# A change to a kernel

A Trainium2 kernel in Tile. Each change is traced through the code before it is run; then its result is given, and at the end why.

## The inputs

From the reference program:

~~~python
D_MODEL = 1024
BATCH = 1
SEQ = 1024
DEPTH = 1
N_META = 16
CHUNK = 128
META_PAD = (-N_META) % CHUNK
RET_HEADS = 8
RET_DK = 64
RET_DV = 128
RET_QK_W = RET_HEADS * RET_DK
RET_V_W = RET_HEADS * RET_DV
MLA_HEADS = 8
MLA_Q_RANK = 384
MLA_KV_RANK = 256
MLA_NOPE = 64
MLA_ROPE = 32
MLA_DV = 64
MLA_QK = MLA_NOPE + MLA_ROPE
D_FF = ((-(-8 * D_MODEL // 3) + 255) // 256) * 256
ROPE_BASE = 10000.0
RMS_EPS = 1e-6
GN_EPS = 1e-5
SPLIT_SIZES = (RET_QK_W, RET_QK_W, RET_V_W, RET_V_W, MLA_Q_RANK, MLA_KV_RANK, MLA_ROPE, D_MODEL, D_MODEL)
SPLIT_IDX = tuple(int(s) for s in np.cumsum(SPLIT_SIZES)[:-1])
D_IN = int(sum(SPLIT_SIZES))
kernel_name = "hybrid_retention_mla_gated_encoder"
_drawn_inputs = setup_inputs
def setup_inputs(seed: int = 0) -> dict:
    key = jax.random.key(seed)
    ks = jax.random.split(key, 24)
    f32 = jnp.float32
    def nrm(k, shape, fan_in):
        return jax.random.normal(k, shape, f32) * (fan_in ** -0.5)
    def gain(k, shape):
        return 1.0 + 0.02 * jax.random.normal(k, shape, f32)
    h_idx = jnp.arange(RET_HEADS, dtype=f32)
    gamma = 1.0 - 2.0 ** (-5.0 - h_idx)
    decay_base = jnp.log(-jnp.log(gamma))
    return {
        'x': jax.random.normal(ks[0], (BATCH, SEQ, D_MODEL), f32),
        'meta_tokens': jax.random.normal(ks[1], (N_META, D_MODEL), f32),
        'norm_mix_w': gain(ks[2], (DEPTH, D_MODEL)),
        'w_in': nrm(ks[3], (DEPTH, D_MODEL, D_IN), D_MODEL),
        'ret_decay_fwd': decay_base[None] + 0.05 * jax.random.normal(ks[4], (DEPTH, RET_HEADS), f32),
        'ret_decay_bwd': decay_base[None] + 0.05 * jax.random.normal(ks[5], (DEPTH, RET_HEADS), f32),
        'ret_gn_w': gain(ks[6], (DEPTH, RET_V_W)),
        'w_ret_out': nrm(ks[7], (DEPTH, RET_V_W, D_MODEL), RET_V_W),
        'mla_q_norm_w': gain(ks[8], (DEPTH, MLA_Q_RANK)),
        'w_uq': nrm(ks[9], (DEPTH, MLA_Q_RANK, MLA_HEADS * MLA_QK), MLA_Q_RANK),
        'mla_kv_norm_w': gain(ks[10], (DEPTH, MLA_KV_RANK)),
        'w_uk': nrm(ks[11], (DEPTH, MLA_KV_RANK, MLA_HEADS * MLA_NOPE), MLA_KV_RANK),
        'w_uv': nrm(ks[12], (DEPTH, MLA_KV_RANK, MLA_HEADS * MLA_DV), MLA_KV_RANK),
        'w_mla_out': nrm(ks[13], (DEPTH, MLA_HEADS * MLA_DV, D_MODEL), MLA_HEADS * MLA_DV),
        'w_o': nrm(ks[14], (DEPTH, D_MODEL, D_MODEL), D_MODEL),
        'norm_ffn_w': gain(ks[15], (DEPTH, D_MODEL)),
        'w_ffn_gate': nrm(ks[16], (DEPTH, D_MODEL, D_FF), D_MODEL),
        'w_ffn_up': nrm(ks[17], (DEPTH, D_MODEL, D_FF), D_MODEL),
        'w_ffn_down': nrm(ks[18], (DEPTH, D_FF, D_MODEL), D_FF),
        'norm_final_w': gain(ks[19], (D_MODEL,)),
    }
def setup_inputs(seed=0):
    import zlib
    import numpy as np
    out = dict(_drawn_inputs(seed))
    spreads = {}
    factors = {'norm_mix_w': 3.718,
     'ret_gn_w': 7.971,
     'mla_q_norm_w': 8.0,
     'mla_kv_norm_w': 8.0,
     'norm_ffn_w': 12.805,
     'norm_final_w': 8.057}
    for name, (base, spread) in spreads.items():
        noise = np.random.default_rng([zlib.crc32(name.encode()), seed]).standard_normal(out[name].shape)
        drawn = base * np.exp(spread * noise) if base else spread * noise
        out[name] = __import__('jax').numpy.asarray(drawn.astype(out[name].dtype))
    for name, factor in factors.items():
        out[name] = (out[name] * factor).astype(out[name].dtype)
    return out
~~~

## The kernel

This version passes the check below. Parts that the changes do not touch are left out, as marked.

~~~python
from contextlib import ExitStack
import numpy as np
import concourse.bass as bass
import concourse.tile as tile
from concourse import mybir
from concourse.masks import make_identity
F32 = mybir.dt.float32
F32R = mybir.dt.float32r
AF = mybir.ActivationFunctionType
ALU = mybir.AluOpType
AX = mybir.AxisListType
PSUM = bass.MemoryType.PSUM
DRAM = bass.MemoryType.DRAM
P = 128
NS, NT, NO = 3, 3, 2
D = 1024
S = 1024
NM = 16
L = S + NM
H = 8
KT = D // P
NB = S // P
EPS = 1e-6
GN_EPS = 1e-5
RCH = ((0, 512), (512, 512))
NAMES = ("11", "t2", "t3", "n1", "21", "t4", "22")
BANK = {"11": "a", "t2": "b", "t3": "c", "n1": "d", "21": "a", "t4": "c", "22": "d"}
QCH = ((0, 384), (384, 384), (768, 256))
ACH = ((0, 384), (384, 384), (768, 272))
LINE = 16
DQ, DG, DL = 3, 3, 4
O_AT = ((6, 1), (6, 2), (6, 3), (7, 0), (7, 1), (7, 2))
C_MIX, C_FFN, C_FIN, C_GN, C_QN, C_KVN = 0, 8, 16, 24, 32, 35
NCOL = 37
def build(nc, tc, A, out):
    top = ExitStack()
    pe, act, dve, pool = nc.tensor, nc.scalar, nc.vector, nc.gpsimd
    count = [0]
    def mk(pl, shape, tag, dt=F32):
        count[0] += 1
        name = f"{tag}_{count[0]}"
        n = int(np.prod(shape[1:]))
        if n % LINE == 0:
            return pl.tile(list(shape), dt, tag=tag, name=name)
        t = pl.tile([shape[0], -(-n // LINE) * LINE], dt, tag=tag, name=name)[:, :n]
        return t if len(shape) == 2 else t.rearrange("p (a b) -> p a b", b=shape[2])
    def fill(pl, n):
        pool.memset(mk(pl, (P, n), "fill"), 0.0)
    def sb(ctx, name, bufs=1, side=None, space=None):
        kw = {"reuse_waits": "tile"}
        if side:
            kw["side"] = side
        if space is not None:
            kw["space"] = space
            if space == DRAM:
                kw = {"space": space}
        return ctx.enter_context(tc.tile_pool(name=name, bufs=bufs, **kw))
    load = nc.sync.dma_start
    store = nc.sync.dma_start
    def f(t):
        return t.bitcast(F32)
    cp = sb(top, "const")
    dram = sb(top, "scratch", space=DRAM)
    warm = mk(cp, (P, 1), "warm")
    pool.memset(warm, 0.0)
    act.activation(warm, warm, AF.Exp)
    ident = mk(cp, (P, P), "ident")
    make_identity(nc, ident)
    ones = mk(cp, (P, 1), "ones")
    pool.memset(ones, 1.0)
    eps_c = mk(cp, (P, 1), "eps")
    pool.memset(eps_c, EPS)
    gneps_c = mk(cp, (P, 1), "gneps")
    pool.memset(gneps_c, GN_EPS)
    cols = mk(cp, (P, NCOL), "cols")
    load(cols, A["cols"])
    rstd = mk(cp, (P, NB + 1), "rstd")
    rst2 = mk(cp, (P, NB + 1), "rst2")
    sq_c = mk(cp, (P, NB + 1), "sq_c")
    skv_c = mk(cp, (P, NB + 1), "skv_c")
    z_d = mk(dram, (4, 8, P, 512), "z_d")
    r_d = mk(dram, (KT, P, S), "r_d")
    s_d = mk(dram, (KT, P, S), "s_d")
    g_d = mk(dram, (KT, P, S), "g_d")
    rg_d = mk(dram, (H, P, S), "rg_d")
    v_d = mk(dram, (H, P, S), "v_d")
    vm_d = mk(dram, (H, NM, P), "vm_d")
    km_d = mk(dram, (2, NM, 256), "km_d")
    qk_d = mk(dram, (2, 4, P, S), "qk_d")
    t_d = mk(dram, (16, P, P), "t_d")
    cq_d = mk(dram, (3, 2, P, S), "cq_d")
    ckv_d = mk(dram, (2, 2, P, L), "ckv_d")
    o_d = mk(dram, (4, P, S), "o_d")
    l_d = mk(dram, (H, NB, P), "l_d")
    h_d = mk(dram, (KT, 2, P, 512), "h_d")
    f_d = mk(dram, (11, 7, P, 512), "f_d")
    def column(c):
        return cols[:, c : c + 1]
    def weights(pl, src, n, tag="w", rawpool=None):
        raw = mk(rawpool or pl, (P, n), tag + "r")
        load(raw, src)
        hi = mk(pl, (P, n), tag + "h", F32R)
        lo = mk(pl, (P, n), tag + "l", F32R)
        act.copy(hi, raw)
        dve.tensor_sub(lo, raw, f(hi))
        return hi, lo
    def mm3(ps, sh, sl, mh, ml, start, stop):
        pe.matmul(ps, sh, mh, start=start, stop=False)
        pe.matmul(ps, sh, ml, start=False, stop=False)
        pe.matmul(ps, sl, mh, start=False, stop=stop)
    def gemm(ps, w, xs, kt, lo, n):
        wh, wl = w
        for k in range(kt):
            ks = slice(k * P, (k + 1) * P)
            xh, xl = xs[k]
            mm3(ps, wh[:, ks], wl[:, ks], xh[:, lo : lo + n], xl[:, lo : lo + n], k == 0, k == kt - 1)
    def slot(pl, dt=F32):
        return mk(pl, (P, 512), "slot", dt)
    def split(t, ph, plo):
        hi, lo = slot(ph, F32R), slot(plo, F32R)
        act.copy(hi, t)
        dve.tensor_sub(lo, t, f(hi))
        return hi, lo
    def token_sums(ps, sq, lo, blocks):
        for b in blocks:
            n = P if b < NB else NM
            pe.matmul(ps[:n, b : b + 1], sq[:, b * P - lo : b * P - lo + n], ones, start=True, stop=True)
    def both(fn, blocks):
        fn(P, slice(blocks[0], min(blocks[-1] + 1, NB)))
        if blocks[-1] == NB:
            fn(NM, slice(NB, NB + 1))
    def spread(pspool, tag, dst, col, blocks, lo=0):
        for g in range(0, len(blocks), 4):
            bl = blocks[g : g + 4]
            ps = mk(pspool, (P, 512), tag)
            w = 0
            for b in bl:
                n = P if b < NB else NM
                pe.matmul(ps[:, w : w + n], col[:n, b : b + 1].broadcast_to([n, P]), ident[:n, :n], start=True, stop=True)
                w += n
            s0 = bl[0] * P - lo
            done = act.copy(dst[:, s0 : s0 + w], ps[:, :w])
        return done
    def seven(pools, srcs, blocks, meta=None):
        wr, ws, wh_, wl_, pm_ = pools
        nq = len(blocks)
        n = nq * P
        a11, a21, a22, a12 = [slot(wr)[:, :n] for _ in range(4)]
        for i, t in enumerate((a11, a21, a22, a12)):
            load(t, srcs[i])
        s1, s2 = [slot(ws)[:, :n] for _ in range(2)]
        pool.tensor_add(s1, a21, a22)
        pool.tensor_sub(s2, s1, a11)
        pool.tensor_sub(a21, a21, a11)
        side = {"11": a11, "t2": s2, "t3": a21, "n1": s1, "21": a12, "t4": a22, "22": s2}
        banks, w, begun = {}, {}, []
        def prod(b, qs=range(nq)):
            k = BANK[b]
            begins = k not in banks
            if begins:
                banks[k] = mk(pm_, (P, 512), "mm")
            ps = banks[k]
            if not len(qs):
                return ps
            if b not in w:
                if b == "22":
                    pool.tensor_sub(s2, s2, a12)
                hi, low = slot(wh_, F32R)[:, :n], slot(wl_, F32R)[:, :n]
                act.copy(hi, side[b])
                dve.tensor_sub(low, side[b], f(hi))
                w[b] = hi, low
            wh, wl = w[b]
            for q in qs:
                ks = slice(q * P, q * P + P)
                xh, xl = blocks[q][b]
                for i, (sw, sx) in enumerate(((wh, xh), (wh, xl), (wl, xh))):
                    pe.matmul(ps, sw[:, ks], sx, start=begins and q == qs[0] and i == 0,
                              stop=q == nq - 1 and i == 2, skip_group_check=True)
                if meta and b in meta[1]:
                    c, stat = meta[1][b]
                    for sw in (wh, wl):
                        pe.matmul(meta[0][:48, c : c + P], stat[q], sw[:, ks], start=not begun,
                                  stop=False, skip_group_check=True)
                        begun.append(1)
            return ps
        return prod
    def seven_out(prod, pl, post, rest=None):
        rest = rest or {}
        r = [rest.get(b, range(4)) for b in NAMES]
        e, v = slot(pl), slot(pl)
        act.copy(e, prod("11", r[0]))
        dve.tensor_add(e, prod("t2", r[1]), e)
        dve.tensor_add(v, prod("t3", r[2]), e)
        dve.tensor_sub(v, v, prod("n1", r[3]))
        post("22", v)
        post("11", prod("21"))
        t = slot(pl)
        dve.tensor_add(t, prod("t4"), e)
        post("21", t)
        dve.tensor_sub(e, e, prod("22"))
        post("12", e)
    def half(name):
        return slice(0, 512) if name[1] == "1" else slice(512, 1024)
    right, right2 = ExitStack(), ExitStack()
    edge = sb(top, "edge", side="right").tile([P, 8], F32, tag="edge", name="edge")
    pool.memset(edge, 0.0)
    with ExitStack() as c1:
        rfill = sb(right, "rfill", 1, side="right")
        fill(rfill, 32)
        mid = ExitStack()
        bta = sb(mid, "tokens_a", 4, side="right")
        mp = sb(mid, "misc", 1, side="right")
        btb = sb(c1, "tokens_b", 4)
        wr1, ws1 = sb(c1, "w1r", 5), sb(c1, "w1s", 2)
        wh1, wl1 = sb(c1, "w1h", 3), sb(c1, "w1l", 3)
        cr = sb(c1, "c1", 6)
        pm = sb(c1, "ps_mm", 4, space=PSUM)
        pc = sb(c1, "ps_core", 4, space=PSUM)
        w7 = (wr1, ws1, wh1, wl1, pm)
        rstd_b = mk(mp, (P, L), "rstd_b")
        um = mk(mp, (P, KT, 48), "um", F32R)
        umd = mk(mp, (P, 4, 48), "umd", F32R)
        places = [bta]
        def block(nm):
            pl = places[0] if nm in ("11", "t2") else btb
            return [mk(pl, (P, 512), t + nm, F32R) for t in "hl"]
        def bsplit(nm, t):
            hi, lo = block(nm)
            act.copy(hi, t)
            dve.tensor_sub(lo, t, f(hi))
            return hi, lo
        def bscale(nm, t, col):
            hi, lo = block(nm)
            act.mul(hi, t, col)
            dve.scalar_tensor_tensor(lo, t, col, f(hi), ALU.mult, ALU.subtract)
            return hi, lo
        def win(i):
            return [A["w_in"][i, b] for b in range(4)]
        def side_copy(name, t):
            if name != "11":
                return t
            g = slot(cr)
            act.copy(g, t)
            return g
        def rg_post(j):
            def post(name, t):
                store(rg_d[2 * j + int(name[0]) - 1, :, half(name)], side_copy(name, t))
            return post
        def rest_out(group, pl):
            for prod, e, post in group:
                dve.tensor_add(e, prod("t2"), e)
            vs = [slot(pl) for _ in group]
            for (prod, e, post), v in zip(group, vs):
                dve.tensor_sub(v, e, prod("n1"))
            for (prod, e, post), v in zip(group, vs):
                dve.tensor_add(v, prod("t3"), v)
                post("22", v)
            for prod, e, post in group:
                t = slot(pl)
                dve.tensor_add(t, prod("t4"), e)
                post("21", t)
            for prod, e, post in group:
                dve.tensor_sub(e, e, prod("22"))
                post("12", e)
        U = [{} for _ in range(4)]
        cc, a1 = ExitStack(), ExitStack()
        tb = sb(cc, "tables")
        hold = sb(a1, "hold", 3)
        with ExitStack() as c2:
            xp, wf, wb = sb(c2, "x", 16), sb(c2, "wfirst", 2), sb(c2, "wfirst_r", 3)
            def xload(k, c):
                t = slot(xp)
                load(t, A["xT"][k, :, c * 512 : c * 512 + 512])
                return t
            def col(k):
                return column(C_MIX + k)
            def wfirst(src, ph, plo):
                raw = slot(wr1)
                load(raw, src)
                return split(raw, ph, plo)
            def products(ps, w, b, q, begins):
                ks = slice(q * P, q * P + P)
                for i, (sw, sx) in enumerate(((w[0], U[q][b][0]), (w[0], U[q][b][1]), (w[1], U[q][b][0]))):
                    pe.matmul(ps, sw[:, ks], sx, start=begins and i == 0, stop=q == 3 and i == 2, skip_group_check=True)
            banks = [mk(pm, (P, 512), "mm") for _ in range(4)]
            x11, x21, wa11, es = [], [], [], []
            for i in range(4):
                x11.append(xload(2 * i, 0))
                wa11.append(wfirst(win(i)[0], wf if i == 3 else wh1, wf if i == 3 else wl1))
                U[i]["11"] = bscale("11", x11[i], col(2 * i))
                for q in range(i):
                    products(banks[i], wa11[i], "11", q, q == 0)
                for j in range(i + 1):
                    products(banks[j], wa11[j], "11", i, i == 0)
            for i in range(4):
                es.append(slot(hold if i < 3 else cr))
                act.copy(es[i], banks[i])
                x21.append(xload(2 * i + 1, 0))
                U[i]["21"] = bscale("21", x21[i], col(2 * i + 1))
            x12, x22, made = [], [], []
            def second(q):
                w1, w2 = col(2 * q), col(2 * q + 1)
                x12.append(xload(2 * q, 1))
                x22.append(xload(2 * q + 1, 1))
                dve.tensor_sub(x11[q], x11[q], x12[q])
                act.mul(x22[q], x22[q], w2)
                U[q]["n1"] = bscale("n1", x11[q], w1)
                dve.scalar_tensor_tensor(x11[q], x11[q], w1, x22[q], ALU.mult, ALU.add)
                hi, lo = U[q]["t2"] = block("t2")
                made[:] = act.copy(hi, x11[q]), dve.tensor_sub(lo, x11[q], f(hi))
            for i in range(4):
                w = wfirst(win(i)[3], wh1, wl1)
                for q in range(4):
                    products(banks[i], w, "21", q, False)
                rg_post(i)("11", banks[i])
                if i in (1, 2):
                    second(2 * i - 2)
                    second(2 * i - 1)
            xm = slot(cr)[:, : KT * NM].rearrange("p (k t) -> p k t", t=NM)
            load(xm, A["xm"].rearrange("p (k t) -> p k t", t=NM))
            dve.tensor_mul(xm, xm, cols[:, C_MIX : C_MIX + KT].unsqueeze(2).broadcast_to([P, KT, NM]))
            xd = slot(cr)[:, : 4 * NM].rearrange("p (k t) -> p k t", t=NM)
            x4 = xm.rearrange("p (q a) t -> p q a t", a=2)
            dve.tensor_sub(xd, x4[:, :, 1, :], x4[:, :, 0, :])
            for dst, src in ((um, xm), (umd, xd)):
                pool.memset(f(dst), 0.0)
                act.copy(dst[:, :, 0:NM], src)
                dve.tensor_sub(dst[:, :, 32:48], src, f(dst)[:, :, 0:NM])
            with tc.issue_after(made[0].ins), tc.issue_after(made[1].ins):
                for q in range(4):
                    dve.scalar_tensor_tensor(x12[q], x12[q], col(2 * q), x22[q], ALU.mult, ALU.subtract)
                    hi, lo = U[q]["t3"] = block("t3")
                    made[:] = act.copy(hi, x12[q]), dve.tensor_sub(lo, x12[q], f(hi))
            with tc.issue_after(made[0].ins), tc.issue_after(made[1].ins):
                for q in range(4):
                    dve.scalar_tensor_tensor(x21[q], x21[q], col(2 * q + 1), x11[q], ALU.mult, ALU.subtract)
                    U[q]["t4"] = bsplit("t4", x21[q])
                for q in range(4):
                    U[q]["22"] = bsplit("22", x22[q])
            rest_out([(seven(w7, win(0), U), es[0], rg_post(0)),
                      (seven((wb, wf, wh1, wl1, pc), win(1), U), es[1], rg_post(1))], cr)
        ume = [um[:, 2 * q, :] for q in range(4)]
        umo = [um[:, 2 * q + 1, :] for q in range(4)]
        umx = [umd[:, q, :] for q in range(4)]
        M1 = {"11": (0, ume), "21": (0, umo)}
        M2 = {"n1": (P, ume), "t4": (P, umx)}
        def meta_sum(ps, lo, n):
            t = slot(cr)[:NM, :n]
            act.copy(t, ps[32:48, lo : lo + n])
            dve.tensor_add(t, ps[0:NM, lo : lo + n], t)
            return t
        dec = mk(tb, (P, 2 * H), "dec")
        kwf, kwb, kwm, gch = [mk(tb, (P, H), t) for t in ("kwf", "kwb", "kwm", "gch")]
        rt = sb(a1, "rope")
        cosf, sinf = mk(rt, (P, S), "cosf"), mk(rt, (P, S), "sinf")
        tm = mk(rt, (NM, 2, 64), "tm")
        ss = [mk(rt, (P, 512), f"ss{c}") for c in range(2)]
        ssm = mk(rt, (P, NM), "ssm")
        xl, sr = sb(a1, "xl", 6), sb(a1, "swap", 3)
        load(cosf, A["cR"])
        load(sinf, A["sR"])
        load(tm, A["tR"].rearrange("t (a c) -> t a c", a=2))
        def squares(c):
            for k in range(KT):
                t = slot(xl)
                load(t, A["xT"][k, :, c * 512 : c * 512 + 512])
                if k == 0:
                    act.square(ss[c], t)
                else:
                    act.square(t, t)
                    pool.tensor_add(ss[c], ss[c], t)
        def input_norm():
            t = slot(xl)[:, : KT * NM]
            load(t, A["xm"])
            act.square(t, t)
            dve.tensor_reduce(ssm, t.rearrange("p (k t) -> p t k", t=NM), axis=AX.X, op=ALU.add)
            ps = mk(pc, (P, 512), "mm")
            for b in range(NB):
                pe.matmul(ps[:, b : b + 1], ss[b // 4][:, (b % 4) * P : (b % 4) * P + P], ones, start=True, stop=True)
            pe.matmul(ps[:NM, NB : NB + 1], ssm, ones, start=True, stop=True)
            def fin(n, bs):
                act.activation(rst2[:n, bs], ps[:n, bs], AF.Sqrt, bias=eps_c[:n], scale=1.0 / D)
                dve.reciprocal(rstd[:n, bs], rst2[:n, bs])
                dve.tensor_mul(rst2[:n, bs], rstd[:n, bs], rstd[:n, bs])
            both(fin, range(NB + 1))
            spread(pc, "mm", rstd_b, rstd, list(range(NB + 1)))
            for c in range(2):
                for t in (cosf, sinf):
                    dve.tensor_mul(t[:, c * 512 : c * 512 + 512], t[:, c * 512 : c * 512 + 512], rstd_b[:, c * 512 : c * 512 + 512])
        def decays():
            idx = slot(xl)
            load(idx, A["idx"][:, : 4 * P])
            idc = mk(rt, (P, 3), "idc")
            load(idc, A["idx"][:, 4 * P :])
            load(dec, A["dec"].broadcast_to([P, 2 * H]))
            act.activation(dec, dec, AF.Exp)
            dve.tensor_scalar(dec, dec, -1.0, None, ALU.mult)
            ip, im = idx[:, 0:P], idx[:, P : 2 * P]
            rowf, rowb = idx[:, 2 * P : 3 * P], idx[:, 3 * P : 4 * P]
            dts = [slot(xl) for _ in range(2)]
            for h in range(H):
                lf, lb = dec[:, h : h + 1], dec[:, H + h : H + h + 1]
                t = dts[h // 4][:, (h % 4) * P : (h % 4) * P + P]
                dve.tensor_scalar(t, ip, lf, None, ALU.mult)
                dve.scalar_tensor_tensor(t, im, lb, t, ALU.mult, ALU.add)
                act.activation(t, t, AF.Exp)
                store(t_d[h], t)
            tts = [slot(xl), slot(sr)]
            for h in range(H):
                hs = slice((h % 2) * 64, (h % 2) * 64 + 64)
                for t, row, o in ((tts[0], rowf, 0), (tts[1], rowb, H)):
                    c = slice((h // 2) * P, (h // 2) * P + P)
                    act.activation(t[hs, c], row[hs], AF.Exp, scale=dec[hs, o + h : o + h + 1])
            for p in range(4):
                for i in range(2):
                    store(t_d[8 + 4 * i + p], tts[i][:, p * P : p * P + P])
            for t, i, o, n in ((kwf, 0, 0, P), (kwb, 1, H, P), (kwm, 2, 0, NM)):
                dve.tensor_scalar(t[:n], dec[:n, o : o + H], idc[:n, i : i + 1], None, ALU.mult)
                act.activation(t[:n], t[:n], AF.Exp)
            act.activation(gch[0:64], dec[0:64, 0:H], AF.Exp, scale=float(P))
            act.activation(gch[64:128], dec[64:128, H : 2 * H], AF.Exp, scale=float(P))
        def project_v(j):
            ps = mk(pc, (P, 512), "mm")
            def post(name, t):
                g = side_copy(name, t)
                pt = mk(pc, (P, 512), "mm")
                for i in range(4):
                    pe.transpose(pt[:, i * P : i * P + P], g[:, i * P : i * P + P], ident)
                vv = slot(cr)
                act.copy(vv, pt)
                store(v_d[2 * j + int(name[0]) - 1, :, half(name)], vv)
            seven_out(seven(w7, win(4 + j), U, (ps, M1 | M2)), cr, post)
            t = meta_sum(ps, 0, 256)
            for h in range(2):
                store(vm_d[2 * j + h], t[:, h * P : h * P + P])
        def project_rope(j, key):
            def post(name, t):
                cs = half(name)
                sw = slot(sr)
                for a, b in ((0, 32), (32, 0), (64, 96), (96, 64)):
                    act.copy(sw[a : a + 32], t[b : b + 32])
                g = slot(cr) if name == "11" else t
                if key:
                    dve.scalar_tensor_tensor(g, t, 0.125, cosf[:, cs], ALU.mult, ALU.mult)
                    dve.scalar_tensor_tensor(sw, sw, 0.125, sinf[:, cs], ALU.mult, ALU.mult)
                else:
                    dve.tensor_mul(g, t, cosf[:, cs])
                    dve.tensor_mul(sw, sw, sinf[:, cs])
                pool.tensor_add(g, g, sw)
                if key:
                    pool.tensor_mul(g, g, rstd_b[:, cs])
                store(qk_d[int(key), 2 * j + int(name[0]) - 1, :, cs], g)
            ps = mk(pc, (P, 512), "mm") if key else None
            seven_out(seven(w7, win((10 if key else 8) + j), U, (ps, M1 | M2) if key else None), cr, post)
            if key:
                x = meta_sum(ps, 0, 256).rearrange("t (h c) -> t h c", c=64)
                y = slot(cr)[:NM, :256].rearrange("t (h c) -> t h c", c=64)
                def table(i, lo, n):
                    return tm[:, i : i + 1, lo : lo + n].broadcast_to([NM, 4, n])
                dve.tensor_mul(y[:, :, 0:32], x[:, :, 32:64], table(1, 0, 32))
                dve.tensor_mul(y[:, :, 32:64], x[:, :, 0:32], table(1, 32, 32))
                dve.tensor_mul(x, x, table(0, 0, 64))
                dve.tensor_add(x, x, y)
                dve.tensor_scalar(x, x, rst2[:NM, NB : NB + 1], 0.125, ALU.mult, ALU.mult)
                store(km_d[j], x.rearrange("t h c -> t (h c)"))
        rest_out([(seven(w7, win(2), U), es[2], rg_post(2))], cr)
        squares(0)
        rest_out([(seven(w7, win(3), U), es[3], rg_post(3))], cr)
        squares(1)
        for j in range(4):
            project_v(j)
            if j == 0:
                input_norm()
                decays()
        for j in range(2):
            project_rope(j, False)
            project_rope(j, True)
        a1.close()
        cw = sb(cc, "core", 1)
        ay = sb(cc, "ay", 6)
        lss = mk(cw, (P, L), "lss")
        def core_pair(p):
            rq, rk = mk(cw, (P, S), "rq"), mk(cw, (P, S), "rk")
            load(rk, qk_d[1, p])
            load(rq, qk_d[0, p])
            kw = mk(cw, (P, NB, 2, P), "kw")
            km = mk(cw, (NM, 2, 64), "km")
            tf, tbk = mk(cw, (P, P), "tf"), mk(cw, (P, P), "tbk")
            load(tf, t_d[8 + p])
            load(tbk, t_d[12 + p])
            for g in range(2):
                ps = mk(pc, (P, 512), "mm").rearrange("p (c i) -> p c i", i=P)
                for c in range(4):
                    pe.transpose(ps[:, c, :], rk[:, (4 * g + c) * P : (4 * g + c + 1) * P], ident)
                for h in range(2):
                    hh = 2 * p + h
                    src = ps[:, :, h * 64 : h * 64 + 64]
                    act.mul(kw[:, 4 * g : 4 * g + 4, h, 0:64], src, kwf[:, hh : hh + 1])
                    dve.tensor_scalar(kw[:, 4 * g : 4 * g + 4, h, 64:128], src, kwb[:, hh : hh + 1], None, ALU.mult)
            load(km, km_d[p // 2, :, (p % 2) * P : (p % 2) * P + P].rearrange("t (h c) -> t h c", c=64))
            for h in range(2):
                act.mul(km[:, h, :], km[:, h, :], kwm[:NM, 2 * p + h : 2 * p + h + 1])
            return rq, rk, kw, km, tf, tbk
        def core(p, h, rq, rk, kw, km, tf, tbk):
# ... lines 505 to 524 left out
            st = mk(cw, (P, NB, P), "st")
            u0 = mk(pc, (P, 512), "mm")
            pe.matmul(u0[:64, :P], km[:, h, :], vm, start=True, stop=True)
            act.copy(st[0:64, 0, :], u0[:64, :P])
            pool.memset(st[64:128, NB - 1, :], 0.0)
            ups = [mk(pc, (P, 512), "mm").rearrange("p (c i) -> p c i", i=P) for g in range(2)]
            for c in range(NB):
                pe.matmul(ups[c // 4][:, c % 4, :], kw[:, c, h, :], v[:, c, :], start=True, stop=True)
            g64f, g64b = gch[0:64, hh : hh + 1], gch[64:128, hh : hh + 1]
            for c in range(NB - 1):
# ... lines 535 to 540 left out
            for g in range(2):
                y = mk(pc, (P, 512), "mm").rearrange("p (c i) -> p c i", i=P)
                for c in range(4):
                    b = 4 * g + c
                    pe.matmul(y[:, c, :], aa[g][:, c, :], v[:, b, :], start=True, stop=False)
                    pe.matmul(y[:, c, :], qw[:, b, :], st[:, b, :], start=False, stop=True)
                ys.append(y)
            bn = mk(cw, (P, NB, 6), "bn")
            mv = mk(cw, (P, NB, 2), "mv")
            sd = mk(cw, (P, NB), "sd")
            for c in range(NB):
                dve.bn_stats(bn[:, c, :], ys[c // 4][:, c % 4, :])
                dve.bn_aggr(mv[:, c, :], bn[:, c, :])
            act.activation(sd, mv[:, :, 1], AF.Sqrt, bias=gneps_c)
            dve.reciprocal(sd, sd)
            for g in range(2):
                cs = slice(g * 512, g * 512 + 512)
                sil = slot(ay)
                load(sil, rg_d[hh, :, cs])
                pool.tensor_mul(sil, sil, rstd_b[:, cs])
                act.activation(sil, sil, AF.Silu)
                yn = slot(ay).rearrange("p (c i) -> p c i", i=P)
                for c in range(4):
                    b = 4 * g + c
                    dve.tensor_scalar(yn[:, c, :], ys[g][:, c, :], mv[:, b, 0:1], sd[:, b : b + 1], ALU.subtract, ALU.mult)
                yt = mk(pc, (P, 512), "mm")
                for c in range(4):
                    pe.transpose(yt[:, c * P : c * P + P], yn[:, c, :], ident)
                dve.scalar_tensor_tensor(sil, yt, column(C_GN + hh), sil, ALU.mult, ALU.mult)
                store(z_d[p, (0, 7, 4, 6)[2 * h + g]], sil)
        def z_sums(p):
            n1, t3, t2, t4 = [slot(ay) for _ in range(4)]
            for t, i in ((n1, 0), (t3, 7), (t2, 6), (t4, 4)):
                load(t, z_d[p, i])
            pool.tensor_sub(n1, n1, t3)
            pool.tensor_sub(t3, t3, t2)
            pool.tensor_add(t2, t2, n1)
            pool.tensor_sub(t4, t4, t2)
            for t, i in ((n1, 3), (t3, 2), (t2, 1), (t4, 5)):
                store(z_d[p, i], t)
        def gate_post(dst, m0):
            def post(name, t):
                cs = half(name)
                g = slot(cr) if name == "11" else t
                (dve if name == "11" else pool).tensor_mul(g, t, rstd_b[:, cs])
                act.activation(g, g, AF.Sigmoid)
                store(dst[m0 + int(name[0]) - 1, :, cs], g)
            return post
        kr_d = [mk(dram, (48, L), f"kr{j}") for j in range(2)]
        def latent_part(t, c, dst, col, first):
            n = c.stop - c.start
            hi = slot(cr, F32R)[:, :n]
            act.mul(hi, t, col)
            if first:
                act.square(lss[:, c], t)
            else:
# ... lines 597 to 602 left out
            store(dst[1][:, c], lo)
        def latent_norm(col, nk, post, blocks):
            ps = mk(pc, (P, 512), "mm")
            token_sums(ps, lss, 0, blocks)
            def fin(n, bs):
                dve.scalar_tensor_tensor(col[:n, bs], ps[:n, bs], 1.0 / (nk * P), rst2[:n, bs], ALU.mult, ALU.mult)
                act.activation(col[:n, bs], col[:n, bs], AF.Sqrt, bias=eps_c[:n])
                dve.reciprocal(col[:n, bs], col[:n, bs])
                dve.scalar_tensor_tensor(col[:n, bs], col[:n, bs], post, rstd[:n, bs], ALU.mult, ALU.mult)
            both(fin, blocks)
# ... lines 613 to 628 left out
        tail = slice(S, L)
        def project_kv():
            ps = mk(pc, (P, 512), "mm")
            def post(name, t):
                k = int(name[0]) - 1
                latent_part(t, half(name), ckv_d[k], column(C_KVN + k), name in ("11", "22"))
            seven_out(seven(w7, win(20), U, (ps, M1 | M2)), cr, post)
            t = meta_sum(ps, 0, 256)
            pt = mk(pc, (P, 512), "mm")
            for k in range(2):
                pe.transpose(pt[:, k * NM : k * NM + NM], t[:, k * P : k * P + P], ident[:NM, :NM])
                latent_part(pt[:, k * NM : k * NM + NM], tail, ckv_d[k], column(C_KVN + k), k == 0)
            latent_norm(skv_c, 2, 1.0, range(NB + 1))
        def project_q():
            def post(name, t):
                k = int(name[0]) - 1
                latent_part(t, half(name), cq_d[k], column(C_QN + k), name in ("11", "22"))
            seven_out(seven(w7, win(21), U), cr, post)
        def project_key():
            ps = mk(pc, (P, 512), "mm")
            def post(name, t):
                if name[0] == "1":
                    latent_part(t, half(name), cq_d[2], column(C_QN + 2), False)
                else:
                    shared_key(t[:48], half(name))
            seven_out(seven(w7, win(22), U, (ps, M2)), cr, post)
            t = meta_sum(ps, P, 48)
            pt = mk(pc, (P, 512), "mm")
            pe.transpose(pt[:48, :NM], t, ident[:NM, :NM])
            ks = slot(cr)[:48, :NM]
            act.copy(ks, pt[:48, :NM])
            shared_key(ks, tail)
            latent_norm(sq_c, 3, 96.0**-0.5, range(NB))
        def project_gates(i):
            seven_out(seven(w7, win(12 + i), U), cr, gate_post(g_d if i < 4 else s_d, 2 * (i % 4)))
        fillers = [lambda i=i: project_gates(i) for i in range(8)]
        fillers[6:6] = [project_q, project_key, project_kv]
        for p in range(4):
            t = core_pair(p)
            for h in range(2):
                core(p, h, *t)
                if 2 * p + h != 1:
                    fillers.pop(0)()
            z_sums(p)
        while len(fillers) > 2:
            fillers.pop(0)()
        cc.close()
        places[0] = sb(c1, "z_a", 4)
        zx = ExitStack()
        zr = sb(zx, "z_raw", 4)
        Z = [{} for _ in range(4)]
        def z_split(nm):
            for q in range(4):
                raw = slot(zr)
                load(raw, z_d[q, NAMES.index(nm)])
                Z[q][nm] = bsplit(nm, raw)
        z_split("11")
        fillers.pop(0)()
        z_split("t2")
        fillers.pop(0)()
        for nm in NAMES[2:]:
            z_split(nm)
        zx.close()
        mid.close()
        issued = []
        def ret_post(j):
            def post(name, t):
                m, cs = 2 * j + int(name[0]) - 1, half(name)
                g = slot(cr)
                load(g, g_d[m, :, cs])
                dve.tensor_mul(g, t, g)
                issued.append(store(r_d[m, :, cs], g))
            return post
        def ret_out(j):
            seven_out(seven(w7, A["w_ro"][j], Z), cr, ret_post(j))
        ret_out(0)
        ret_out(1)
        ap = sb(right, "latent", 1, side="right")
        cq = [(mk(ap, (P, S), f"cqh{k}", F32R), mk(ap, (P, S), f"cql{k}", F32R)) for k in range(3)]
        ckv = [tuple(mk(ap, (P, 1152), f"ck{j}{k}", F32R)[:, :L] for j in "hl") for k in range(2)]
        for i, (dst, src) in enumerate([(t, cq_d[k][j]) for k in range(3) for j, t in enumerate(cq[k])] + [
                (t, ckv_d[k][j]) for k in range(2) for j, t in enumerate(ckv[k])]):
            with tc.issue_after(issued[1 + i * 3 // 5].ins):
                load(f(dst), src)
        swp = sb(right, "skv", 1, side="right")
        skv_b = mk(swp, (P, L), "skv_b")
        fill(swp, 112)
        wa = sb(right, "wa", 1, side="right")
        spread(pc, "mm", skv_b, skv_c, list(range(NB + 1)))
        qr_d = [[mk(dram, (P, S), f"qr{i}{j}") for j in range(2)] for i in range(2)]
        wx = []
        for i in range(2):
            raw = slot(cr)[:, :384]
            load(raw, A["w_uq"][4 + i])
            hi = mk(wa, (P, 384), ("qh", "qr")[i], F32R)
            low = slot(cr, F32R)[:, :384] if i else mk(wa, (P, 384), "ql", F32R)
            act.copy(hi, raw)
            dve.tensor_sub(low, raw, f(hi))
            wx.append((hi, low))
        ret_out(2)
        last = seven(w7, A["w_ro"][3], Z)
        for lo, n in RCH:
            c = slice(lo, lo + n)
            cm, sm = slot(cr), slot(cr)
            load(cm, A["cM"][:, c])
            load(sm, A["sM"][:, c])
            xx = []
            for i in range(2):
                ps = mk(pc, (P, 512), "mm")
                gemm(ps, wx[i], cq, 3, lo, n)
                xx.append(ps)
            for i in range(2):
                ta, tb_ = slot(cr), slot(cr)
                dve.tensor_mul(ta, xx[i], cm)
                dve.tensor_mul(tb_, xx[1 - i], sm)
                (pool.tensor_add if i else pool.tensor_sub)(ta, ta, tb_)
                hi = slot(cr, F32R)
                act.copy(hi, ta)
                dve.tensor_sub(ta, ta, f(hi))
                store(qr_d[i][0][:, c], f(hi))
                store(qr_d[i][1][:, c], ta)
        seven_out(last, cr, ret_post(3))
    with ExitStack() as c1:
        qk = sb(c1, "qk", 3)
        vp = sb(c1, "v", 1)
        vt = mk(vp, (P, NB + 1, H, P), "vt", F32R)
        pool.memset(f(vt)[0:48, NB], 0.0)
        ps_s = sb(c1, "ps_s", NS, space=PSUM)
        ps_t = sb(c1, "ps_t", NT, space=PSUM)
        ps_o = sb(c1, "ps_o", NO, space=PSUM)
        w2 = sb(c1, "att2", 2)
        w4 = sb(c1, "att4", 4)
        qk_t = {}
        def heads_begin(p):
# ... lines 763 to 775 left out
        def heads_k(p, wk, lo, n):
            c = slice(lo, lo + n)
            ps = mk(*((ps_o, (P, 512), "o") if p else (ps_t, (P, 512), "t")))
            gemm(ps[:, :n], wk, ckv, 2, lo, n)
            for h in range(2):
                k = qk_t[2 * p + h][1]
                hs = slice(64 * h, 64 * h + 64)
                kf = mk(w2, (64, 384), "kf")
                dve.tensor_mul(kf[:, :n], ps[hs, :n], skv_b[hs, c])
                act.copy(k[0][0:64, c], kf[:, :n])
                pool.tensor_sub(k[1][0:64, c], kf[:, :n], f(k[0])[0:64, c])
        def heads_q(p, wq, lo, n):
# ... lines 788 to 814 left out
        def turn(pr, s, pt):
            for g in range(2):
                tp = mk(ps_t, (P, 4, P), "t")
                for i in range(4):
                    b = 4 * g + i
                    pe.transpose(tp[:, i, :], pr[:, b * P : (b + 1) * P], ident)
                d = (slice(None), slice(4 * g, 4 * g + 4), slice(s * P, (s + 1) * P))
                act.copy(pt[0][d], tp)
                dve.tensor_sub(pt[1][d], tp, f(pt[0])[d])
        def turn_meta(prs, pt):
            tm = mk(ps_t, (P, 4, P), "t")
            for s in range(2):
                pe.transpose(tm[:NM, s, :], prs[s][:, S:L], ident)
            tmf = tm[:NM, 0:2, :].rearrange("p s i -> p (s i)")
            pool.memset(f(pt[0])[0:48, NB, :], 0.0)
            act.copy(pt[0][:NM, NB, :], tmf)
            dve.tensor_sub(pt[0][32:48, NB, :], tmf, f(pt[0])[:NM, NB, :])
        def inverse(hh, qc, sums):
            sm = mk(w4, (P, 2), "sm")
            dve.reciprocal(sm, sums)
            tp = mk(ps_t, (P, 4, P), "t")
            pe.transpose(tp[:2, 0, :], sm, ident)
            rr = mk(w4, (2, P), "rr")
            act.copy(rr, tp[:2, 0, :])
            store(l_d[hh, 2 * qc : 2 * qc + 2], rr)
            lb = mk(w4, (64, 256), "lb")
            load(lb, l_d[hh, 2 * qc : 2 * qc + 2].rearrange("b i -> (b i)").unsqueeze(0).broadcast_to([64, 256]))
            return lb
# ... lines 843 to 860 left out
        for lo, n in ACH:
            heads_k(0, w0[1], lo, n)
        for lo, n in QCH:
# ... lines 864 to 866 left out
        def soft(unit, s):
            hh, qc = unit
            if s == 0:
                sums_t[unit] = mk(w4, (P, 2), "sums")
            return softmax(hh, 2 * qc + s, s, sums_t[unit])
# ... lines 872 to 889 left out
        def mix(what):
            if what:
                hh, qc, pt = what
                mix_values(hh, qc, pt, lb_t[hh, qc])
# ... lines 894 to 932 left out
    with ExitStack() as c1:
# ... lines 934 to 941 left out
        pm = sb(c1, "ps_mm3", 7, space=PSUM)
        pr_ = sb(c1, "ps_r3", 1, space=PSUM)
        def wsplit(t):
            return split(t, wh3, wl3)
        def pieces(src, n):
            w = []
            for lo in range(0, n, 512):
                c = min(512, n - lo)
                raw = slot(wr3)
                load(raw[:, :c], src[:, lo : lo + c])
                hi, low = slot(wh3, F32R), slot(wl3, F32R)
                act.copy(hi[:, :c], raw[:, :c])
                dve.tensor_sub(low[:, :c], raw[:, :c], f(hi)[:, :c])
                w.append((hi, low))
            return w
        def gemm_p(ps, w, xs, kt, c, cols=slice(0, 512)):
            for k in range(kt):
                wh, wl = w[k // 4]
                ks = slice((k % 4) * P, (k % 4) * P + P)
                xh, xl = xs[k][c]
                mm3(ps, wh[:, ks], wl[:, ks], xh[:, cols], xl[:, cols], k == 0, k == kt - 1)
        o = [o_s[2 * k : 2 * k + 2] for k in range(3)]
        o.append([split(o3[c], bt, bt) for c in range(2)])
# ... lines 965 to 1036 left out
        w7 = (wr3, ws3, wh3, wl3, pm)
        for j in range(11):
            sil = {}
            def gate_post(name, t):
                cs = slice(0, 512) if name[1] == "1" else slice(512, 1024)
                if name == "11":
                    g = slot(xr)
                    dve.tensor_mul(g, t, rs2_b[:, cs])
                else:
                    g = t
                    pool.tensor_mul(g, g, rs2_b[:, cs])
                act.activation(g, g, AF.Silu)
                pool.tensor_mul(g, g, rs2_b[:, cs])
                sil[name] = g
            def up_post(name, t):
                g = sil[name]
                dve.tensor_mul(g, t, g)
# ... lines 1054 to 1078 left out
        w7 = (wr3, ws3, wh3, wl3, pm)
# ... lines 1080 to 1113 left out
        def finish(lo, n):
            c, cs = lo // 512, slice(lo % 512, lo % 512 + n)
            rb = rs2_b[:, lo : lo + n]
            for i in range(KT):
                hm = acc[i][c][:, cs]
                (pool if i in (2, 5, 7) else dve).tensor_mul(hm, hm, rb)
                store(out[i, :, lo : lo + n], hm)
# ... lines 1121 to 1130 left out
        for m, lo, n in [(m, *e) for e in ((0, 512), (512, 256), (768, 256)) for m in range(KT)]:
# ... lines 1132 to 1157 left out
def _tiles(w):
    k, m = w.shape
    return w.reshape(k // P, P, m // P, P).transpose(2, 1, 0, 3).reshape(m // P, P, k)
def _quads(w):
    k, m = w.shape
    t = w.reshape(k // 256, 2, P, m // 256, 2, P).transpose(3, 1, 4, 2, 0, 5).reshape(m // 256, 4, P, k // 2)
    return t[:, [0, 1, 3, 2]]
def host_arrays(inp):
# ... lines 1166 to 1192 left out
    pos = np.concatenate([np.arange(NM, L), np.arange(NM)]).astype(np.float32)
    def rot(half):
        inv = np.float32(10000.0) ** (-np.arange(half, dtype=np.float32) / np.float32(half))
        ang = inv.astype(np.float32)[:, None] * pos[None, :]
        return np.cos(ang).astype(np.float32), np.sin(ang).astype(np.float32)
# ... lines 1198 to 1202 left out
    a["cM"] = np.tile(c, (H, 1))
    a["sM"] = np.tile(s, (H, 1))
# ... lines 1205 to 1211 left out
def kernel(**inputs):
# ... lines 1213 to 1216 left out
    aps = {n: nc.dram_tensor("in_" + n, a.shape, mybir.dt.from_np(a.dtype), kind="ExternalInput").ap() for n, a in arrays.items()}
    out = nc.dram_tensor("out_y", (KT, P, S), F32, kind="ExternalOutput").ap()
# ... lines 1219 to 1224 left out
~~~

## The check

Each version is built for the chip and then run in the instruction-level simulator with its race detector on. The run must end, and the outputs must be finite and agree with the reference within bounds. A version can fail by a data race, a semaphore race, a deadlock, NaN or inf, wrong values, a read of memory that it has not written, or a refusal by the build. The simulator fills memory that was never written with NaN and refuses most reads of bytes that still belong to an earlier tile. Tile gives a tile its slot at its first write; tiles of one tag take their slots in the order in which the code first writes them, while other ready work may be reordered; a deadlock over slots is found when the kernel is built.

## Change 1, to the kernel above

~~~diff
--- before.py
+++ after.py
@@ -29,6 +29,7 @@
 ACH = ((0, 384), (384, 384), (768, 272))
 LINE = 16
 DQ, DG, DL = 3, 3, 4
+NP = 6
 O_AT = ((6, 1), (6, 2), (6, 3), (7, 0), (7, 1), (7, 2))
 C_MIX, C_FFN, C_FIN, C_GN, C_QN, C_KVN = 0, 8, 16, 24, 32, 35
 NCOL = 37
@@ -88,6 +89,8 @@
     km_d = mk(dram, (2, NM, 256), "km_d")
     qk_d = mk(dram, (2, 4, P, S), "qk_d")
     t_d = mk(dram, (16, P, P), "t_d")
+    n_d = mk(dram, (NB + 1, P), "n_d")
+    e_d = mk(dram, (NP - 4, P, 512), "e_d")
     cq_d = mk(dram, (3, 2, P, S), "cq_d")
     ckv_d = mk(dram, (2, 2, P, L), "ckv_d")
     o_d = mk(dram, (4, P, S), "o_d")
@@ -217,7 +220,6 @@
         pm = sb(c1, "ps_mm", 4, space=PSUM)
         pc = sb(c1, "ps_core", 4, space=PSUM)
         w7 = (wr1, ws1, wh1, wl1, pm)
-        rstd_b = mk(mp, (P, L), "rstd_b")
         um = mk(mp, (P, KT, 48), "um", F32R)
         umd = mk(mp, (P, 4, 48), "umd", F32R)
         places = [bta]
@@ -265,7 +267,7 @@
         U = [{} for _ in range(4)]
         cc, a1 = ExitStack(), ExitStack()
         tb = sb(cc, "tables")
-        hold = sb(a1, "hold", 3)
+        hold = sb(a1, "hold", NP - 1)
         with ExitStack() as c2:
             xp, wf, wb = sb(c2, "x", 16), sb(c2, "wfirst", 2), sb(c2, "wfirst_r", 3)
             def xload(k, c):
@@ -282,7 +284,12 @@
                 ks = slice(q * P, q * P + P)
                 for i, (sw, sx) in enumerate(((w[0], U[q][b][0]), (w[0], U[q][b][1]), (w[1], U[q][b][0]))):
                     pe.matmul(ps, sw[:, ks], sx, start=begins and i == 0, stop=q == 3 and i == 2, skip_group_check=True)
-            banks = [mk(pm, (P, 512), "mm") for _ in range(4)]
+            first = list(range(4)) + list(range(12, 12 + NP - 4))
+            def first_post(i):
+                if i < 4:
+                    return rg_post(i)
+                return lambda name, t: store(g_d[2 * (i - 4) + int(name[0]) - 1, :, half(name)], side_copy(name, t))
+            banks = [mk(pm if i < 4 else pc, (P, 512), "mm") for i in range(NP)]
             x11, x21, wa11, es = [], [], [], []
             for i in range(4):
                 x11.append(xload(2 * i, 0))
@@ -292,11 +299,6 @@
                     products(banks[i], wa11[i], "11", q, q == 0)
                 for j in range(i + 1):
                     products(banks[j], wa11[j], "11", i, i == 0)
-            for i in range(4):
-                es.append(slot(hold if i < 3 else cr))
-                act.copy(es[i], banks[i])
-                x21.append(xload(2 * i + 1, 0))
-                U[i]["21"] = bscale("21", x21[i], col(2 * i + 1))
             x12, x22, made = [], [], []
             def second(q):
                 w1, w2 = col(2 * q), col(2 * q + 1)
@@ -308,14 +310,26 @@
                 dve.scalar_tensor_tensor(x11[q], x11[q], w1, x22[q], ALU.mult, ALU.add)
                 hi, lo = U[q]["t2"] = block("t2")
                 made[:] = act.copy(hi, x11[q]), dve.tensor_sub(lo, x11[q], f(hi))
-            for i in range(4):
-                w = wfirst(win(i)[3], wh1, wl1)
+            for i in range(4, NP):
+                w = wfirst(win(first[i])[0], wh1, wl1)
+                for q in range(4):
+                    products(banks[i], w, "11", q, q == 0)
+            for i in range(NP):
+                es.append(slot(hold if i < NP - 1 else cr))
+                act.copy(es[i], banks[i])
+                if i < 4:
+                    x21.append(xload(2 * i + 1, 0))
+                    U[i]["21"] = bscale("21", x21[i], col(2 * i + 1))
+            for i in range(NP):
+                w = wfirst(win(first[i])[3], wh1, wl1)
                 for q in range(4):
                     products(banks[i], w, "21", q, False)
-                rg_post(i)("11", banks[i])
-                if i in (1, 2):
-                    second(2 * i - 2)
-                    second(2 * i - 1)
+                first_post(i)("11", banks[i])
+                if i in (0, 2):
+                    second(i)
+                    second(i + 1)
+            for i in range(4, NP):
+                store(e_d[i - 4], es[i])
             xm = slot(cr)[:, : KT * NM].rearrange("p (k t) -> p k t", t=NM)
             load(xm, A["xm"].rearrange("p (k t) -> p k t", t=NM))
             dve.tensor_mul(xm, xm, cols[:, C_MIX : C_MIX + KT].unsqueeze(2).broadcast_to([P, KT, NM]))
@@ -339,6 +353,7 @@
                     U[q]["22"] = bsplit("22", x22[q])
             rest_out([(seven(w7, win(0), U), es[0], rg_post(0)),
                       (seven((wb, wf, wh1, wl1, pc), win(1), U), es[1], rg_post(1))], cr)
+        rstd_b = mk(sb(mid, "factor", 1, side="right"), (P, L), "rstd_b")
         ume = [um[:, 2 * q, :] for q in range(4)]
         umo = [um[:, 2 * q + 1, :] for q in range(4)]
         umx = [umd[:, q, :] for q in range(4)]
@@ -419,6 +434,15 @@
                 act.activation(t[:n], t[:n], AF.Exp)
             act.activation(gch[0:64], dec[0:64, 0:H], AF.Exp, scale=float(P))
             act.activation(gch[64:128], dec[64:128, H : 2 * H], AF.Exp, scale=float(P))
+        def finish_gates(tiles):
+            for d, m, name, fn in tiles:
+                t = slot(xl)
+                load(t, d[m, :, half(name)])
+                dve.tensor_mul(t, t, rstd_b[:, half(name)])
+                act.activation(t, t, fn)
+                store(d[m, :, half(name)], t)
+        unfinished = [(rg_d, m, name, AF.Silu) for m in range(H) for name in ("11", "12")]
+        unfinished += [(g_d, 2 * j, "11", AF.Sigmoid) for j in range(NP - 4)]
         def project_v(j):
             ps = mk(pc, (P, 512), "mm")
             def post(name, t):
@@ -472,6 +496,8 @@
             if j == 0:
                 input_norm()
                 decays()
+            else:
+                finish_gates(unfinished[6 * j - 6 : 6 * j])
         for j in range(2):
             project_rope(j, False)
             project_rope(j, True)
@@ -557,8 +583,6 @@
                 cs = slice(g * 512, g * 512 + 512)
                 sil = slot(ay)
                 load(sil, rg_d[hh, :, cs])
-                pool.tensor_mul(sil, sil, rstd_b[:, cs])
-                act.activation(sil, sil, AF.Silu)
                 yn = slot(ay).rearrange("p (c i) -> p c i", i=P)
                 for c in range(4):
                     b = 4 * g + c
@@ -661,8 +685,13 @@
             latent_norm(sq_c, 3, 96.0**-0.5, range(NB))
         def project_gates(i):
             seven_out(seven(w7, win(12 + i), U), cr, gate_post(g_d if i < 4 else s_d, 2 * (i % 4)))
-        fillers = [lambda i=i: project_gates(i) for i in range(8)]
-        fillers[6:6] = [project_q, project_key, project_kv]
+        def rest_gates(i):
+            e = slot(cr)
+            load(e, e_d[i])
+            rest_out([(seven(w7, win(12 + i), U), e, gate_post(g_d, 2 * i))], cr)
+        gates = [lambda i=i: project_gates(i) for i in range(2, 8)]
+        rests = [lambda i=i: rest_gates(i) for i in range(2)]
+        fillers = gates[:4] + [rests[0], project_q, rests[1], project_key, project_kv] + gates[4:]
         for p in range(4):
             t = core_pair(p)
             for h in range(2):
@@ -714,7 +743,12 @@
         skv_b = mk(swp, (P, L), "skv_b")
         fill(swp, 112)
         wa = sb(right, "wa", 1, side="right")
-        spread(pc, "mm", skv_b, skv_c, list(range(NB + 1)))
+        row = mk(pc, (P, 512), "mm")
+        pe.transpose(row[: NB + 1, :P], skv_c, ident)
+        rowc = slot(cr)[: NB + 1, :P]
+        act.copy(rowc, row[: NB + 1, :P])
+        store(n_d, rowc)
+        load(skv_b, n_d.rearrange("b i -> (b i)")[:L].unsqueeze(0).broadcast_to([P, L]))
         qr_d = [[mk(dram, (P, S), f"qr{i}{j}") for j in range(2)] for i in range(2)]
         wx = []
         for i in range(2):
@@ -727,27 +761,27 @@
             wx.append((hi, low))
         ret_out(2)
         last = seven(w7, A["w_ro"][3], Z)
+        xx = {}
+        for lo, n in RCH:
+            for i in range(2):
+                xx[lo, i] = mk(pc, (P, 512), "mm")
+                gemm(xx[lo, i], wx[i], cq, 3, lo, n)
+        seven_out(last, cr, ret_post(3))
         for lo, n in RCH:
             c = slice(lo, lo + n)
             cm, sm = slot(cr), slot(cr)
             load(cm, A["cM"][:, c])
             load(sm, A["sM"][:, c])
-            xx = []
-            for i in range(2):
-                ps = mk(pc, (P, 512), "mm")
-                gemm(ps, wx[i], cq, 3, lo, n)
-                xx.append(ps)
             for i in range(2):
                 ta, tb_ = slot(cr), slot(cr)
-                dve.tensor_mul(ta, xx[i], cm)
-                dve.tensor_mul(tb_, xx[1 - i], sm)
+                dve.tensor_mul(ta, xx[lo, i], cm)
+                dve.tensor_mul(tb_, xx[lo, 1 - i], sm)
                 (pool.tensor_add if i else pool.tensor_sub)(ta, ta, tb_)
                 hi = slot(cr, F32R)
                 act.copy(hi, ta)
                 dve.tensor_sub(ta, ta, f(hi))
                 store(qr_d[i][0][:, c], f(hi))
                 store(qr_d[i][1][:, c], ta)
-        seven_out(last, cr, ret_post(3))
     with ExitStack() as c1:
         qk = sb(c1, "qk", 3)
         vp = sb(c1, "v", 1)
~~~

### Trace

1. Hunks in order.
- `NP = 6`; DRAM tiles `n_d` (9,128) and `e_d` (2,128,512).
- `rstd_b` leaves `mp` for a right-side pool "factor", opened after `c2` closes.
- `hold` goes from 3 to 5 slots.
- `banks` becomes six: four in `pm`, two in `pc` (tag "mm"); `first` = [0,1,2,3,12,13]; `first_post` stores raw gate quadrants to `g_d`.
- The `es`/"21" loops run to 6, `second` moves to i in (0,2), `es[4]` and `es[5]` are stored to `e_d`.
- `finish_gates` scales and activates 18 DRAM pieces; `core` loses its scale and Silu.
- `rest_gates` and a new `fillers` order.
- `skv_b` is built by a transpose of `skv_c`, a store to `n_d` and a broadcast load, in place of `spread`.
- Four `xx` banks of `pc` are filled before `seven_out(last, ...)`.

2. SBUF during `c2`, per partition, slots of 2 KiB. `hold` adds 2 × 2048 = 4096 bytes. `rstd_b` removes 1040 × 4 = 4160 bytes. The net is −64 bytes, so the peak does not grow. After `c2`, `hold` is 4096 bytes larger while `xp`, `wf`, `wb` (42 KiB) have given way to `rt`, `xl`, `sr`: 8 + 0.5 + 4 + 12 + 6 KiB plus small tiles, about 31 KiB. That phase stays below the first. `rstd_b` is written by `spread` in `input_norm`, after its new allocation, and `mid.close()` follows the last filler.

3. Slots in the first phase. Do the six banks fit? `banks[0..3]` take the four `pm` slots, `banks[4]` and `banks[5]` two of four `pc` slots. Each ends at `side_copy("11", banks[i])`, before `seven((wb, wf, wh1, wl1, pc), ...)` needs three. Weights: `wa11[0..2]` hold the three `wh1`/`wl1` slots until the i = 3 products of the first loop; the weight for i = 4 takes a slot that those products free, and they depend on nothing later. `es[0..4]` fill the five `hold` slots. `es[5]` is a `cr` slot, followed by six `side_copy` slots of `cr`, each released by its own store, so at most one slot stays pinned until `store(e_d[1], es[5])`. `es[3]` now sits in `hold`, read by `rest_out` before `a1.close()`. `xp` still sees 16 tiles. No cycle forms.

4. Accumulation flags for the new banks. `products(banks[4], w, "11", q, q == 0)` starts once at q = 0; the "21" products use `False` and add onto it. `act.copy(es[i], banks[i])` reads between the two, which the Trainium skill, "PSUM — Partial Sum Buffer", allows when synchronised, and Tile tracks that read against the later matmul writes. `second` at i = 0 runs q = 0, 1 and at i = 2 runs q = 2, 3, covering all four; it overwrites `x11[q]` only after `bscale("11", ...)` has read it.

5. Gate values. `first_post(4)("11", ...)` stores raw `g_d[0, :, 0:512]`, `first_post(5)` raw `g_d[2, :, 0:512]`. `unfinished` has 16 + 2 = 18 entries; j = 1, 2, 3 take [0:6], [6:12], [12:18]. The last slice ends with (g_d, 0, "11") and (g_d, 2, "11"). All `rg_d` halves are stored by the `rest_out` calls before the `project_v` loop, and `rstd_b` is written at j = 0. `rest_gates(i)` posts "22", "21", "12" through `gate_post(g_d, 2 * i)`, giving m = 2i+1, 2i+1, 2i: with the "11" piece, `g_d[0..3]` is complete. `gates` covers i = 2..7. `fillers` has 4 + 5 + 2 = 11 entries: 7 popped in the core loop, 2 by the `while`, 2 at the `z_split` lines. `project_q`, `project_key`, `project_kv` keep their order and stand at positions 5, 7, 8, all before `cc.close()`, as `lss` requires. Coverage is exact.

6. The `xx` reorder. `row` is released by `act.copy(rowc, ...)`, so the four `xx` tiles take all four `pc` slots. `seven_out(last, ...)` has no meta argument and uses `pm` only; `ret_post` uses `cr`. In the rope loop `cm` and `sm` stay live while `ta`, `tb_`, `hi` take three more: five of six `cr` slots. `wx[1]`'s `low` in `cr` is released by the gemms, now earlier than before. This closes without a deadlock.

7. Who writes `skv_c` before `pe.transpose(row[: NB + 1, :P], skv_c, ident)`? It is `mk(cp, (P, NB + 1), "skv_c")`, 128 × 9 inside a 16-column tile, with no memset. The printed writer is `latent_norm(skv_c, 2, 1.0, range(NB + 1))`, through `both(fin, blocks)`: `fn(P, slice(0, 8))` writes partitions 0..127 of columns 0..7, and `fn(NM, slice(NB, NB + 1))` writes partitions 0..15 of column 8. Partitions 16..127 of column 8, 112 elements, are never written.

8. The removed `spread` read `col[:n, b : b + 1]` with `n = NM` at b = 8, so it stayed within partitions 0..15. The new transpose passes the whole `skv_c`, 128 partitions × 9 columns, and so reads those 112 elements. `cp` is the first pool opened and lives to the end, so these bytes belong to no earlier tile: they hold the simulator's NaN fill.

9. Where does the NaN go? The Trainium skill, "TensorE: Matmul & The Clock Gate", gives the transpose as `in.T @ identity`. Row 8 of the output comes from column 8 of `skv_c`. As a pure move, `row[8, 16:128]` is NaN. As a product, NaN × 0 spoils all of row 8. Either way `act.copy(rowc, row[: NB + 1, :P])` reads NaN and `store(n_d, rowc)` carries it to DRAM. The load takes `[:L]`, flat elements 0..1039: rows 0..7 and `n_d[8, 0:16]`. In the product case those 16 are NaN, reach `skv_b[:, 1024:1040]`, then `kf` in `heads_k` for the chunk (768, 272), and the meta keys of every head. In the move case the NaN stays in `row`, `rowc` and `n_d`, still on the way. How the simulator evaluates a transpose, the Trainium skill does not say.

10. `softmax`, `shared_key`, `mix_values` and parts of `core` are left out; the finding above does not rest on them.

11. Weighing. Space, slots, flags and gate coverage close in steps 2 to 6. The one fault is the transpose over `skv_c[16:128, 8]`, met on every schedule. The bytes are unwritten rather than owned by an earlier tile, so they hold the simulator's NaN fill, and NaN then likely appears in `row`. A report as an unwritten read ranks second; a pass needs a pure-move transpose and no check on the way. The forecast is a failure by NaN.

Verdict before the run: it produces NaN or inf (chance of passing: 20 in 100).

### Result

The version produced NaN or inf.

~~~text
NonfiniteError: mm_1325_6425 has 112 nan elements, 9.722222222222223%
~~~

## Trying a fix

Steps 7 to 9 found it, and the move case of step 9 holds. `mm_1325_6425` is the tile `row`: 112 elements are `row[8, 16:128]`, and 112 / (9 × 128) is 9.722 %. Clearing `skv_c` at its creation supplies them and keeps the single transpose.

~~~diff
--- before.py
+++ after.py
@@ -80,4 +80,5 @@
     sq_c = mk(cp, (P, NB + 1), "sq_c")
     skv_c = mk(cp, (P, NB + 1), "skv_c")
+    pool.memset(skv_c, 0.0)
     z_d = mk(dram, (4, 8, P, 512), "z_d")
     r_d = mk(dram, (KT, P, S), "r_d")
~~~

`latent_norm` overwrites every element that the broadcast load of `n_d` uses, and the 112 others are now zero in `row`, `rowc` and `n_d[8, 16:128]`. The memset adds no tile and no space, and Tile orders it before the writes in `fin`. The main risk is a second fault after `row`, in the new load of `skv_b` or the moved rope loop, which the stopped run may not have reached. Chance of passing: 86 in 100.

The patched version passed the check.

The run confirms that the cleared `skv_c` lets the whole check pass, so neither the load of `skv_b` nor the moved rope loop hid a second fault there; the patched version was not run on a chip. The patch cures the unwritten read and gives up no part of the change, at the price of one small memset. No other printed line reads a whole tile whose last column is short: `spread` still cuts `rstd` with `col[:n]`.

## Why change 1 failed

The rule comes from the code and the simulator's NaN fill: a transpose reads all elements of its input, so its writers must cover all those whose results a later line reads, as `act.copy(rowc, row[: NB + 1, :P])` does here, including those that the load of `skv_b` does not take. Before the change `spread` protected these lines, as it read `col[:n, b : b + 1]` with `n = NM` for the last block.

Harm on a chip is unsettled (not run). The Trainium skill, "TensorE: Matmul & The Clock Gate", gives the transpose as `in.T @ identity`. If stale non-finite bytes spread along row 8 there, they would reach `n_d[8, 0:16]`, which the load takes; if each element only moves, they stay in elements beyond `[:L]`.

The trace in hindsight. Steps 7 and 8 decided it. One detail of step 5 is false: the "11" pieces `rg_d[m, :, 0:512]` with even m are stored through `first_post(i)("11", banks[i])`, not by `rest_out`, which posts only "22", "21" and "12". All pieces are still stored before the `project_v` loop, so its conclusion stands. Step 9 left open whether the simulator moves or multiplies: 112 NaN rather than 128 shows a move, so `n_d[8, 0:16]` and `skv_b` would have stayed finite there. Step 11's other doubts are settled too: the simulator reports NaN on the way and did not refuse the read as unwritten. Step 2 summed changes in space only, since the full total was not formed; the build accepted it. Step 7 counted only the printed writer of `skv_c`; the count of 112 shows that no left-out line fills the rest of column 8 before the transpose.

To carry over. When a per-block read that is cut to the written rows (`col[:n]`) is replaced by a transpose of the whole tile, list which partitions of each column its writers cover, the short last block above all.
